# Transformer layer: gated linear and sparse attention, then gated feed-forward

A Trainium2 kernel in Tile, and a series of changes to it. Each change is traced through the code, then its result is given.

The kernel normalises a 256-token input, projects it, mixes it by gated linear attention and three-branch sparse attention, applies `w_out` with the residual, and runs a gated feed-forward in 11 column blocks. The large matmuls take fp32 operands split into two parts and accumulate in eight PSUM banks. In the feed-forward, `gate_up` forms a block's gate and up products, using seven products instead of eight for the pairs in `SEVENS`; `turn_act` transposes the activations into `hi` and `lo`, and `down` adds their product with `w_down` onto `h_sb`. `drive` interleaves side generators from `urgent` and `later` with the main ones, one step for each `pace` units of credit. The framework takes dependencies from the order in which the instructions are written and sets every semaphore, so a read must be written after the write that it needs.

## The inputs

The reference program's inputs, by name, type and shape:

~~~text
x: float32 [1, 256, 2048]
attn_norm_g: float32 [1, 2048]
w_in: float32 [1, 2048, 5672]
gla_conv_w: float32 [1, 4, 2048]
gla_gate_w2: float32 [1, 16, 512]
gla_gate_b: float32 [1, 512]
gla_norm_g: float32 [1, 256]
nsa_q_norm_g: float32 [1, 128]
nsa_kc_norm_g: float32 [1, 128]
nsa_ks_norm_g: float32 [1, 128]
nsa_kw_norm_g: float32 [1, 128]
cmp_k_pos: float32 [1, 32, 128]
cmp_k_w1: float32 [1, 4096, 128]
cmp_k_w2: float32 [1, 128, 128]
cmp_v_pos: float32 [1, 32, 128]
cmp_v_w1: float32 [1, 4096, 128]
cmp_v_w2: float32 [1, 128, 128]
w_out: float32 [1, 2048, 2048]
ffn_norm_g: float32 [1, 2048]
w_gate: float32 [1, 2048, 5632]
w_up: float32 [1, 2048, 5632]
w_down: float32 [1, 5632, 2048]
~~~

## The kernel

This version passes the check below.

~~~python
from contextlib import ExitStack, nullcontext
import concourse.bass as bass
import concourse.tile as tile
from concourse import mybir
from concourse._compat import with_exitstack
from concourse.masks import make_identity
F32 = mybir.dt.float32
F32R = mybir.dt.float32r
BF16 = mybir.dt.bfloat16
AF = mybir.ActivationFunctionType
ALU = mybir.AluOpType
AX = mybir.AxisListType
P = 128
S = 256
NT = S // P
D = 2048
KT = D // P
DFF = 5632
FB = 512
NFB = DFF // FB
EPS = 1e-6
NEG = -1e30
ISQ = 128.0 ** -0.5
NCMP = 15
TAU = 16.0
WARM = (3, 2, 1)
LINE = 256
LEVELS = (0, 1, 2, 4, 8, 16, 32, 64)
NLEV = len(LEVELS)
C_LR, C_GO, C_NQ, C_KC, C_KS, C_KW, C_NG = 2048, 2064, 3088, 4112, 4624, 5136, 5648
@with_exitstack
def kernel_body(
    ctx: ExitStack, tc: tile.TileContext, x, attn_norm_g, w_in, conv_w, gate_w2, gate_b, gla_norm_g,
    q_g, kc_g, ks_g, kw_g, k_pos, k_w1, k_w2, v_pos, v_w1, v_w2, w_out, ffn_norm_g, w_gate, w_up, w_down,
    out,
):
    nc = tc.nc
    act, mm = nc.scalar.activation, nc.tensor.matmul
    TT, TS, STT = nc.vector.tensor_tensor, nc.vector.tensor_scalar, nc.vector.scalar_tensor_tensor
    kp = ctx.enter_context(tc.tile_pool(name="kp", bufs=1))
    gp = ctx.enter_context(tc.tile_pool(name="gp", bufs=1))
    pp = ctx.enter_context(tc.tile_pool(name="pp", bufs=8, space=bass.MemoryType.PSUM))
    cp = tc.alloc_tile_pool(name="cp", bufs=1)
    s1p = tc.alloc_tile_pool(name="s1p", bufs=1)
    s2p = tc.alloc_tile_pool(name="s2p", bufs=1)
    wp = tc.alloc_tile_pool(name="wp", bufs=2)
    n_tiles = [0]
    def slot(pool, tag, bufs, align=None):
        def f(shape, dt=F32):
            n_tiles[0] += 1
            return pool.tile([P] + list(shape), dt, tag=tag, bufs=bufs, name=f"{tag}_{n_tiles[0]}", align_bytes=align)
        return f
    g4, g2, g1, small = slot(gp, "g4", 21, LINE), slot(s2p, "g2", 13), slot(s1p, "g1", 7), slot(s1p, "sm", 12)
    g4m = slot(s2p, "g4m", 2, LINE)
    def bank():
        n_tiles[0] += 1
        return pp.tile([P, 512], F32, tag="bank", name=f"bank_{n_tiles[0]}")
    def behind(op):
        return tc.issue_after(op.ins) if op is not None else nullcontext()
    def f32(t):
        return t.bitcast(F32)
    urgent, later = [], []
    def side():
        for queue in (urgent, later):
            while queue:
                try:
                    next(queue[0])
                    return
                except StopIteration:
                    queue.pop(0)
    def drain(queue):
        while queue:
            for _ in queue.pop(0):
                pass
    def drive(mains, pace):
        credit = 0.0
        for m in mains:
            for units in m:
                credit += units
                while credit >= pace:
                    side()
                    credit -= pace
    last = {}
    def weight(tag, nk, w, bufs, dt=F32R):
        n_tiles[0] += 1
        if tag == "raw":
            t = wp.tile([P, 4 * 536], dt, tag=tag, bufs=bufs, name=f"{tag}_{n_tiles[0]}")
            return t[:, :nk * w].rearrange("p (k w) -> p k w", w=w)
        line = LINE // 4
        t = wp.tile([P, 2, 9 * line], dt, tag=tag, bufs=bufs, name=f"{tag}_{n_tiles[0]}", align_bytes=LINE)
        return t[:, :nk, :w]
    def load(src, nk, w):
        r = weight("raw", nk, w, 3, F32)
        last["dma"] = nc.sync.dma_start(r, src)
        return r
    def split(r, nk, w, k0=0, fine=False):
        res = []
        for k in range(k0, nk, 2):
            h, o = weight("hi", 2, w, 4), weight("lo", 2, w, 4)
            for i, n in ((0, 1), (1, 1)) if fine else ((0, 2),):
                act(h[:, i:i + n], r[:, k + i:k + i + n], AF.Copy)
                TT(o[:, i:i + n], r[:, k + i:k + i + n], f32(h[:, i:i + n]), ALU.subtract)
            res += [(h[:, 0], o[:, 0]), (h[:, 1], o[:, 1])]
        return res
    def fetch(mat, k0, nk, c0, w):
        return load(mat[k0 * P:(k0 + nk) * P, c0:c0 + w].rearrange("(k p) w -> p k w", p=P), nk, w)
    xv = x.rearrange("(t p) d -> p t d", p=P)
    NQ = 4
    def load_x(q):
        xt = g4([NT, 512])
        nc.sync.dma_start(xt, xv[:, :, q * 512:(q + 1) * 512])
        return xt
    def small_loads():
        nc.sync.dma_start(rows[0:16, :], ffn_norm_g.rearrange("o (c p) -> (o c) p", p=P))
        for i, a in enumerate((q_g, kc_g, ks_g, kw_g)):
            nc.sync.dma_start(rows[16 + i:17 + i, :], a)
        nc.sync.dma_start(rows2[0:64, :], conv_w.rearrange("o i (c p) -> (o i c) p", p=P))
        nc.sync.dma_start(rows2[64:96, :], k_pos[0])
        nc.sync.dma_start(rows2[96:128, :], v_pos[0])
        nc.sync.dma_start(w2b[0:16, :], gate_w2[0])
        nc.sync.dma_start(w2b[16:17, :], gate_b)
        nc.sync.dma_start(gng, gla_norm_g.to_broadcast([P, 256]))
        nc.sync.dma_start(cw2[:, 0, :], k_w2[0])
        nc.sync.dma_start(cw2[:, 1, :], v_w2[0])
    wi = w_in[0]
    W0 = 528
    rows0, rows, rows2 = g1([P]), g1([P]), g1([P])
    w2b = cp.tile([17, 512], F32, name="w2b")
    gng = cp.tile([P, 256], F32, name="gng")
    cw2 = cp.tile([P, 2, P], F32, name="cw2")
    nc.sync.dma_start(rows0[0:16, :], attn_norm_g.rearrange("o (c p) -> (o c) p", p=P))
    x_sb, first = [g4([NT, 512])], [weight("raw", 4, W0, 3, F32)]
    for c in range(2):
        k = slice(2 * c, 2 * c + 2)
        nc.sync.dma_start(x_sb[0][:, :, c * 256:(c + 1) * 256], xv[:, :, c * 256:(c + 1) * 256])
        nc.sync.dma_start(first[0][:, k], wi[2 * c * P:(2 * c + 2) * P, C_LR:C_LR + W0].rearrange("(k p) w -> p k w", p=P))
    x_sb.append(load_x(1))
    first.append(fetch(wi, 4, 4, C_LR, W0))
    x_sb += [load_x(2), load_x(3)]
    warm = g1([2, P])
    nc.vector.memset(warm, 0.0)
    act(g1([P]), warm[:, 0, :], AF.Silu)
    wb = bank()
    def warm_up(n):
        for _ in range(n):
            mm(wb[:, :256], warm[:, 0, :], warm, start=True, stop=True)
    warm_up(WARM[0])
    ident = kp.tile([P, P], F32, name="ident")
    make_identity(nc, ident)
    mhalf = kp.tile([P, 16], F32, name="mhalf")
    nc.gpsimd.memset(mhalf, -0.5)
    def transpose(o, i, n=P):
        return nc.tensor.transpose(o, i, ident[:n, :n])
    def rsqrt_(o, i):
        nc.gpsimd.tensor_tensor(o, i, mhalf[:i.shape[0], :i.shape[1]], ALU.pow)
    cols = kp.tile([P, 164], F32, name="cols")
    pc = bank()
    have_rows = transpose(pc[:, 0:16], rows0[:16, :], 16)
    have_cols = nc.vector.tensor_copy(cols[:, 0:16], pc[:, 0:16])
    ag, fg, gains = cols[:, 0:16], cols[:, 16:32], cols[:, 32:36]
    cw = cols[:, 36:100].rearrange("p (i c) -> p i c", i=4)
    pos = cols[:, 100:164].rearrange("p (w j) -> p w j", w=2)
    kgain = cp.tile([P, 3], F32, name="kgain")
    def cols_rest():
        for _ in range(8):
            yield
        with behind(last["dma"]):
            small_loads()
        for _ in range(20):
            yield
        pc = bank()
        transpose(pc[:, 0:P], rows2)
        transpose(pc[:, P:P + 20], rows[:20, :], 20)
        nc.vector.tensor_copy(cols[:, 36:164], pc[:, 0:P])
        nc.vector.tensor_copy(cols[:, 16:36], pc[:, P:P + 20])
        TS(kgain, gains[:, 1:4], gains[:, 0:1], None, ALU.mult)
        TS(gng, gng, ISQ, None, ALU.mult)
    def flip(src, q, gcol, hi, lo):
        for pair in range(2):
            p = bank()
            for j in range(2):
                k = 2 * pair + j
                for t in range(NT):
                    last["t"] = transpose(p[:, j * S + t * P:j * S + (t + 1) * P], src[:, t, k * P:(k + 1) * P])
                yield
            for part in range(2):
                for j in range(2):
                    k = 2 * pair + j
                    g, v = gcol[:, 4 * q + k:4 * q + k + 1], p[:, j * S:(j + 1) * S]
                    if part == 0:
                        last["a"] = act(hi[:, k, :], v, AF.Copy, scale=g)
                    else:
                        STT(lo[:, k, :], v, g, f32(hi[:, k, :]), ALU.mult, ALU.subtract)
    def squares(src, q, ss):
        for t in range(NT):
            junk = g2([512])
            act(junk, src[:, t, :], AF.Square, accum_out=ss[:, t, q:q + 1])
    def rms(out, ss):
        ms = small([NT])
        nc.vector.tensor_reduce(ms, ss, AX.X, ALU.add)
        TS(ms, ms, 1.0 / D, EPS, ALU.mult, ALU.add)
        rsqrt_(out, ms)
    def chunk(banks, xh, xl, ws, first_, end, parts=((0, 512),), t_first=False, onto=False):
        order = [(k, t) for k in range(4) for t in range(NT)]
        if t_first:
            order.sort(key=lambda kt: kt[1])
        for k, t in order:
            wh, wl = ws[k]
            for i, (a, m) in enumerate(((xh, wh), (xh, wl), (xl, wh))):
                for (off, w), bk in zip(parts, banks):
                    last["mm"] = mm(
                        bk[t], a[:, k, t * P:(t + 1) * P], m[:, off:off + w],
                        start=(first_ and k == 0 and i == 0), stop=(end and k == 3 and i == 2), skip_group_check=onto)
                yield 2
    n_h, n_l = [], []
    def proj(c0, evac, parts=((0, 512),), start=None):
        w = parts[-1][0] + parts[-1][1]
        banks = [[bank()[:, :pw] for _ in range(NT)] for _, pw in parts]
        ws = start(0) if start else None
        for q in range(NQ):
            if not start:
                ws = split(fetch(wi, 4 * q, 4, c0, w), 4, w)
            for i, u in enumerate(chunk(banks, n_h[q], n_l[q], ws, q == 0, q == 3, parts)):
                yield u
                if start and i == 6 and q < 3:
                    with behind(last["mm"] if q == 0 else None):
                        nxt = start(q + 1)
            if start and q < 3:
                ws = nxt
        evac(banks)
    ssx = cp.tile([P, NT, NQ], F32, name="ssx")
    rx = cp.tile([P, NT], F32, name="rx")
    rx2 = cp.tile([P, NT], F32, name="rx2")
    def first_chunk(q):
        hi, lo = g4([4, S], F32R), g4([4, S], F32R)
        n_h.append(hi)
        n_l.append(lo)
        r = first[q] if q < 2 else fetch(wi, 4 * q, 4, C_LR, W0)
        turn = flip(x_sb[q], q, ag, hi, lo)
        next(turn)
        next(turn)
        if q == 0:
            with behind(last["t"]):
                warm_up(WARM[1])
        next(turn)
        with behind(have_cols if q == 0 else None), behind(last["a"]):
            res = split(r, 2, W0, fine=q == 0)
        for _ in turn:
            pass
        if q == 0:
            with behind(last["t"]):
                warm_up(WARM[2])
        with behind(last["a"]):
            res += split(r, 4, W0, 2)
            squares(x_sb[q], q, ssx)
        if q == 3:
            rms(rx, ssx)
            TT(rx2, rx, rx, ALU.mult)
            urgent.append(cols_rest())
        return res
    lrT = cp.tile([17, S], F32, name="lrT")
    nc.gpsimd.memset(lrT, 1.0)
    gout = [g4([NT, 512]) for _ in range(2)]
    def ev_go(b):
        def f(banks):
            if b == 0:
                lr = small([NT, 16])
                for t in range(NT):
                    TS(lr[:, t, :], banks[0][t][:, 0:16], rx[:, t:t + 1], None, ALU.mult)
            for t in range(NT):
                at = 0
                for bk in banks:
                    src = bk[t][:, 16:] if b == 0 and at == 0 else bk[t]
                    n = src.shape[1]
                    act(gout[b][:, t, at:at + n], src, AF.Silu, scale=rx[:, t:t + 1])
                    at += n
            if b == 0:
                later.append(gla_gate(lr))
        return f
    lmask = cp.tile([P, NLEV, P], F32, name="lmask")
    cneg = cp.tile([P, 2, P], BF16, name="cneg")
    identb = cp.tile([P, P], BF16, name="identb")
    mneg = cp.tile([P, NT, NCMP], F32, name="mneg")
    mone = cp.tile([P, NT, NCMP], F32, name="mone")
    def affine(ap, pattern, base, cm, fill=0.0):
        nc.gpsimd.affine_select(
            out=ap, in_=ap, pattern=pattern, compare_op=ALU.is_ge, fill=fill, base=base, channel_multiplier=cm)
    def constants():
        nc.gpsimd.memset(lmask, 1.0)
        for li, l in enumerate(LEVELS):
            if l == 0:
                affine(lmask[:, li, :], [[-1, P]], 0, 1)
                affine(lmask[:, li, :], [[1, P]], 0, -1)
                continue
            nb = P // (2 * l)
            v = lmask[:, li, :].rearrange("p (b h i) -> p b h i", h=2, i=l)
            nc.gpsimd.memset(v[:, :, 0, :], 0.0)
            affine(v[:, :, 1, :], [[-2 * l, nb], [0, l]], 0, 1)
            affine(v[:, :, 1, :], [[2 * l, nb], [0, l]], l - 1, -1)
        cnegf = g1([2, P])
        nc.gpsimd.memset(cnegf, 0.0)
        affine(cnegf, [[0, 2], [-1, P]], 0, 1, NEG)
        nc.vector.tensor_copy(cneg, cnegf)
        nc.vector.tensor_copy(identb, ident)
        nc.gpsimd.memset(mneg, 0.0)
        affine(mneg, [[P, NT], [-16, NCMP]], -31, 1, NEG)
        nc.gpsimd.memset(mone, 1.0)
        affine(mone, [[P, NT], [-16, NCMP]], -31, 1, 0.0)
    dec = {}
    def gla_gate(lr):
        dec["f"], dec["r"] = g4m([4, S]), g4m([4, S])
        nc.gpsimd.memset(dec["r"], 0.0)
        for _ in range(20):
            yield
        p = bank()
        for t in range(NT):
            transpose(p[:16, t * P:(t + 1) * P], lr[:, t, :])
        nc.vector.tensor_copy(lrT[:16, :], p[:16, :S])
        for _ in range(24):
            yield
        z, pz = dec["f"], []
        for i in range(2):
            pz.append(bank())
            for h in range(2):
                c = (2 * i + h) * P
                mm(pz[i][:, h * S:(h + 1) * S], w2b[:, c:c + P], lrT, start=True, stop=True)
                yield
        for i in range(2):
            act(z[:, 2 * i:2 * i + 2, :], pz[i], AF.Abs)
        yield
        act(z, z, AF.Exp, scale=-1.0)
        for _ in range(4):
            yield
        act(z, z, AF.Ln, bias=1.0)
        for i in range(2):
            zi = z[:, 2 * i:2 * i + 2, :]
            STT(zi, pz[i].rearrange("p (h s) -> p h s", h=2), 0.0, zi, ALU.min, ALU.subtract)
        yield
    qT, kT = g4([4, S]), g4([4, S])
    v_sb = [g4([1024]) for _ in range(NT)]
    def turn_pair(src, pair):
        p = bank()
        for j in range(2):
            for t in range(NT):
                c = (2 * pair + j) * P
                transpose(p[:, j * S + t * P:j * S + (t + 1) * P], src[:, t, c:c + P])
            yield
        return p.rearrange("p (j s) -> p j s", j=2)
    def scaled(banks):
        u = g4([NT, 512])
        for t in range(NT):
            act(u[:, t, :], banks[0][t], AF.Copy, scale=rx[:, t:t + 1])
        return u
    def conv(u, ct, dst):
        for _ in range(8):
            yield
        for pair in range(2):
            ps = yield from turn_pair(u, pair)
            y = g2([2, S])
            for c in range(2):
                ch = ct + 2 * pair + c
                TS(y[:, c, :], ps[:, c, :], cw[:, 3, ch:ch + 1], None, ALU.mult)
                for i in range(1, 4):
                    STT(y[:, c, i:], ps[:, c, :S - i], cw[:, 3 - i, ch:ch + 1], y[:, c, i:], ALU.mult, ALU.add)
            yield from dst(pair, y)
    def ev_conv(ct, dst):
        def f(banks):
            urgent.append(conv(scaled(banks), ct, dst))
        return f
    def to_qk(dst):
        def f(pair, y):
            act(dst[:, 2 * pair:2 * pair + 2, :], y, AF.Silu)
            yield
        return f
    def to_v(b):
        def f(pair, y):
            act(y, y, AF.Silu)
            c0 = (4 * b + 2 * pair) * P
            for _ in range(10):
                yield
            p = bank()
            for t in range(NT):
                for c in range(2):
                    transpose(p[:, t * S + c * P:t * S + (c + 1) * P], y[:, c, t * P:(t + 1) * P])
                yield
            for t in range(NT):
                nc.scalar.copy(v_sb[t][:, c0:c0 + 2 * P], p[:, t * S:(t + 1) * S])
        return f
    m_h, m_l = {}, {}
    def gla_decay(hp):
        e = dec[hp] = {}
        hs = slice(2 * hp, 2 * hp + 2)
        def cut(a, l):
            return a.rearrange("p h (n r i) -> p (h n) r i", r=2, i=l)
        f_, r_, q_, k_ = (a[:, hs, :] for a in (dec["f"], dec["r"], qT, kT))
        for l in LEVELS[1:]:
            e[l] = g2([2, S])
            f, r, q, k, ev = (cut(a, l) for a in (f_, r_, q_, k_, e[l]))
            n = f.shape[1]
            act(ev[:, :, 1, :], f[:, :, 1, :], AF.Exp, scale=1.0 / TAU)
            if l > 1:
                act(ev[:, :, 0, :], r[:, :, 0, :], AF.Exp, scale=1.0 / TAU)
            yield
            yield
            TT(r[:, :, 0, :], r[:, :, 0, :], f[:, :, 1, l - 1:l].to_broadcast([P, n, l]), ALU.add)
            TT(f[:, :, 1, :], f[:, :, 1, :], f[:, :, 0, l - 1:l].to_broadcast([P, n, l]), ALU.add)
            if l > 1:
                TT(ev[:, :, 0, :], ev[:, :, 0, :], k[:, :, 0, :], ALU.mult)
            else:
                nc.vector.tensor_copy(ev[:, :, 0, :], k[:, :, 0, :])
            TT(ev[:, :, 1, :], ev[:, :, 1, :], q[:, :, 1, :], ALU.mult)
            yield
            yield
        off = e["off"] = g2([2, S])
        for b, (a, m) in enumerate(((r_, k_), (f_, q_))):
            tb = slice(b * P, (b + 1) * P)
            act(off[:, :, tb], a[:, :, tb], AF.Exp, scale=1.0 / TAU)
            TT(off[:, :, tb], off[:, :, tb], m[:, :, tb], ALU.mult)
        yield
    def gla_scores(h, b, res):
        tb = slice(b * P, (b + 1) * P)
        e, sc = dec[h // 2], g1([P])
        nc.gpsimd.memset(sc, 0.0)
        for part in (LEVELS[4:], LEVELS[:4]):
            p, at = bank(), 0
            todo = []
            for l in part:
                if l == 0:
                    u, w, o, n = kT[:, h, tb], qT[:, h, tb], p[:, at:at + P], P
                    todo.append((sc, lmask[:, 0, :], o))
                else:
                    u = e[l][:, h % 2, tb]
                    w, so, mk = (a.rearrange("p (n r i) -> p n r i", r=2, i=l)[:, :, 1, :]
                                 for a in (u, sc, lmask[:, LEVELS.index(l), :]))
                    o, n = p[:, at:at + P // 2].rearrange("p (n i) -> p n i", i=l), P // 2
                    todo.append((so, mk, o))
                mm(o, u, w, start=True, stop=True)
                at += n
                yield
            for t in todo:
                nc.vector.copy_predicated(t[0], t[1].bitcast(mybir.dt.uint32), t[2])
        res["s"] = sc
    def gla_out(h, r0, r1):
        pof = bank()
        off = dec[h // 2]["off"][:, h % 2, :]
        mm(pof[:, 0:P], off[:, 0:P], off[:, P:], start=True, stop=True)
        yield
        sof = g1([P])
        act(sof, pof[:, 0:P], AF.Copy)
        ve = slice(h * 256, (h + 1) * 256)
        po = bank()
        mm(po[:, 0:256], r0["s"], v_sb[0][:, ve], start=True, stop=True)
        yield
        mm(po[:, 256:512], r1["s"], v_sb[1][:, ve], start=True, stop=False)
        yield
        mm(po[:, 256:512], sof, v_sb[0][:, ve], start=False, stop=True)
        yield
        ss = small([NT])
        for t in range(NT):
            junk = g1([256])
            act(junk, po[:, t * 256:(t + 1) * 256], AF.Square, accum_out=ss[:, t:t + 1])
        ro = small([NT])
        TS(ro, ss, ISQ * ISQ / 256, EPS, ALU.mult, ALU.add)
        rsqrt_(ro, ro)
        y = g2([NT, 256])
        gv = slice((h % 2) * 256, (h % 2 + 1) * 256)
        for t in range(NT):
            STT(y[:, t, :], po[:, t * 256:(t + 1) * 256], ro[:, t:t + 1], gng, ALU.mult, ALU.mult)
            TT(y[:, t, :], y[:, t, :], gout[h // 2][:, t, gv], ALU.mult)
        urgent.append(gla_turn(h, y))
    def gla_turn(h, y):
        for _ in range(20):
            yield
        if h % 2 == 0:
            m_h[h // 2], m_l[h // 2] = g4([4, S], F32R), g4([4, S], F32R)
        p = bank()
        for j in range(2):
            for t in range(NT):
                transpose(p[:, j * S + t * P:j * S + (t + 1) * P], y[:, t, j * P:(j + 1) * P])
            yield
        put_mix(h // 2, slice(2 * (h % 2), 2 * (h % 2) + 2), slice(0, S), p.rearrange("p (j s) -> p j s", j=2))
    def in_parts(hi, lo, ps):
        act(hi, ps, AF.Copy)
        TT(lo, ps, f32(hi), ALU.subtract)
    def put_mix(i, js, ts, ps):
        in_parts(m_h[i][:, js, ts], m_l[i][:, js, ts], ps)
    def gla_mix():
        units = [(h, b) for h in range(4) for b in range(NT)]
        res = {u: {} for u in units}
        yield from gla_decay(0)
        nxt = iter(())
        for i, (h, b) in enumerate(units):
            if i == 1:
                nxt = gla_decay(1)
            if i == 4:
                yield from nxt
            for _ in gla_scores(h, b, res[h, b]):
                yield
                next(nxt, None)
            if b == 0 and h > 0:
                yield from gla_out(h - 1, res[h - 1, 0], res[h - 1, 1])
        for _ in range(7):
            yield
        yield from gla_out(3, res[3, 0], res[3, 1])
    st = {}
    def ev_kc(banks):
        urgent.append(turn_kc(scaled(banks)))
    def turn_kc(u):
        for _ in range(8):
            yield
        st["uT"] = g4([2, 2, S])
        for pair in range(2):
            ps = yield from turn_pair(u, pair)
            nc.scalar.copy(st["uT"][:, pair], ps)
        later.insert(1 if later else 0, compress())
    def ev_kv(br):
        def f(banks):
            if br == 0:
                for name, shape in (("kh", [2, 2, S]), ("kl", [2, 2, S]), ("vh", [2, NT, S]), ("vl", [2, NT, S])):
                    st[name] = g4(shape, F32R)
            if br == 1:
                gate = st["gate"] = cp.tile([P, NT, 24], F32, name="gate")
            for t in range(NT):
                pv = banks[0][t][:, S:] if br == 0 else banks[1][t][:, :S]
                vh = st["vh"][:, br, t, :]
                act(vh, pv, AF.Copy, scale=rx[:, t:t + 1])
                STT(st["vl"][:, br, t, :], pv, rx[:, t:t + 1], f32(vh), ALU.mult, ALU.subtract)
                key_norm(br, t, banks[0][t])
                if br == 1:
                    gt = small([24])
                    TS(gt, banks[1][t][:, S:], rx[:, t:t + 1], -1.0, ALU.mult, ALU.mult)
                    TS(gt, gt, 80.0, None, ALU.min)
                    act(gt, gt, AF.Exp)
                    TS(gt, gt, 1.0, None, ALU.add)
                    nc.vector.reciprocal(gate[:, t, :], gt)
        return f
    def key_norm(br, t, ps):
        ss = small([2])
        for h in range(2):
            junk = g1([P])
            act(junk, ps[:, h * P:(h + 1) * P], AF.Square, accum_out=ss[:, h:h + 1])
        rk = small([2])
        TS(rk, ss, rx2[:, t:t + 1], 1.0 / 128, ALU.mult, ALU.mult)
        TS(rk, rk, EPS, None, ALU.add)
        rsqrt_(rk, rk)
        TS(rk, rk, rx[:, t:t + 1], None, ALU.mult)
        kk = g1([2, P])
        for h in range(2):
            TS(kk[:, h, :], ps[:, h * P:(h + 1) * P], rk[:, h:h + 1], None, ALU.mult)
        urgent.append(key_turn(br, t, kk))
    def key_turn(br, t, kk):
        for _ in range(12):
            yield
        p = bank()
        for h in range(2):
            transpose(p[:, h * P:(h + 1) * P], kk[:, h, :])
        yield
        g, pv = kgain[:, 1 + br:2 + br], p[:, :S].rearrange("p (h s) -> p h s", h=2)
        kh, kl = (st[name][:, br, :, t * P:(t + 1) * P] for name in ("kh", "kl"))
        act(kh, pv, AF.Copy, scale=g)
        STT(kl, pv, g, f32(kh), ALU.mult, ALU.subtract)
    kcm = cp.tile([P, 2 * NCMP], F32, name="kcm")
    vcm = [cp.tile([P, 2, P], F32R, name=f"vcm{i}") for i in range(2)]
    N2 = 2 * NCMP
    def compress():
        uT = st["uT"]
        for t in vcm:
            nc.gpsimd.memset(f32(t), 0.0)
        for w, w1 in enumerate((k_w1, v_w1)):
            ph = bank()
            nc.vector.memset(ph[:, :P], 0.0)
            for half in range(2):
                j0 = 16 * half
                r = load(w1[0, half * 2048:(half + 1) * 2048, :].rearrange("(j p) h -> p j h", p=P), 16, P)
                blk = g2([16, 2, NCMP])
                for h in range(2):
                    u = uT[:, w, h, j0:j0 + 240].rearrange("p (n j) -> p j n", j=16)
                    TT(blk[:, :, h, :], u, pos[:, w, j0:j0 + 16].unsqueeze(2).to_broadcast([P, 16, NCMP]), ALU.add)
                for _ in range(9):
                    yield
                for j in range(16):
                    g = 32 * (j % 4)
                    mm(ph[g:g + N2, :P], blk[:, j].rearrange("p h n -> p (h n)"), r[:, j, :], start=(half == 0 and j < 4),
                       stop=(half == 1 and j >= 12), tile_position=(0, g), skip_group_check=True)
                    if j % 16 == 15:
                        yield
            hs = g1([P])
            nc.vector.tensor_copy(hs, ph[:, :P])
            for _ in range(6):
                yield
            pt = bank()
            transpose(pt[:, :P], hs)
            hid = g1([32])
            nc.vector.tensor_reduce(hid, pt[:, :P].rearrange("p (g m) -> p m g", g=4), AX.X, ALU.add)
            act(hid, hid, AF.Silu)
            for _ in range(5):
                yield
            pk = bank()
            if w == 0:
                mm(pk[:N2, :P], hid[:, :N2], cw2[:, 0, :], start=True, stop=True)
                ss = small([1])
                junk = g1([P])
                act(junk[:N2], pk[:N2, :P], AF.Square, accum_out=ss[:N2])
                TS(ss[:N2], ss[:N2], 1.0 / 128, EPS, ALU.mult, ALU.add)
                rk = small([1])
                rsqrt_(rk[:N2], ss[:N2])
                kk = g1([P])
                TS(kk[:N2], pk[:N2, :P], rk[:N2], None, ALU.mult)
                for _ in range(25):
                    yield
                pt = bank()
                transpose(pt[:, :N2], kk[:N2, :], N2)
                TS(kcm, pt[:, :N2], kgain[:, 0:1], None, ALU.mult)
            else:
                for h in range(2):
                    mm(pk[:NCMP, h * P:(h + 1) * P], hid[:, h * NCMP:(h + 1) * NCMP], cw2[:, 1, :], start=True, stop=True)
                in_parts(vcm[0][:NCMP], vcm[1][:NCMP], pk[:NCMP, :S].rearrange("p (h d) -> p h d", h=2))
            yield
    nq, sc = {}, {}
    def ev_nq(kv):
        def f(banks):
            ss = small([NT, 4])
            q = g4([NT, 512])
            for t in range(NT):
                for j in range(4):
                    junk = g1([P])
                    act(junk, banks[0][t][:, j * P:(j + 1) * P], AF.Square, accum_out=ss[:, t, j:j + 1])
                nc.vector.tensor_copy(q[:, t, :], banks[0][t])
            s_ = sc[kv] = cp.tile([P, NT, 4], F32, name=f"sc{kv}")
            for t in range(NT):
                TS(s_[:, t, :], ss[:, t, :], rx2[:, t:t + 1], 1.0 / 128, ALU.mult, ALU.mult)
            TS(s_, s_, EPS, None, ALU.add)
            rsqrt_(s_.rearrange("p t h -> p (t h)"), s_.rearrange("p t h -> p (t h)"))
            for t in range(NT):
                TS(s_[:, t, :], s_[:, t, :], rx[:, t:t + 1], ISQ, ALU.mult, ALU.mult)
            urgent.append(turn_q(kv, q))
        return f
    def turn_q(kv, q):
        for _ in range(11):
            yield
        qf, qh, ql = g4([4, S]), g4([4, S], F32R), g4([4, S], F32R)
        for pair in range(2):
            js = slice(2 * pair, 2 * pair + 2)
            ps = yield from turn_pair(q, pair)
            in_parts(qh[:, js], ql[:, js], ps)
            nc.scalar.copy(qf[:, js], ps)
        nq[kv] = qf, qh, ql
    def nsa_scores(kv, t, res):
        ns, tb = (t + 1) * P, slice(t * P, (t + 1) * P)
        scv = sc[kv][:, t, :]
        qf, qh, ql = (a[:, :, tb] for a in nq[kv])
        kh, kl = (st[name][:, :, kv, :ns] for name in ("kh", "kl"))
        gv = st["gate"][:, t, 12 * kv:12 * kv + 12].rearrange("p (h b) -> p b h", b=3)
        pr = [g4([2, 2, ns]) for _ in range(2)] if t else [g4([4, 2, ns])]
        pr = [pr[j // 2][:, j % 2] if t else pr[0][:, j] for j in range(4)]
        mxs, nb, sums = small([4, 2]), small([4, 2]), small([4, 2])
        pc_ = bank()
        for j in range(4):
            p = bank()
            sv = p[:, :2 * ns].rearrange("p (b s) -> p b s", b=2)
            for i, (a, b) in enumerate(((qh, kh), (qh, kl), (ql, kh))):
                mm(sv, a[:, j], b, start=(i == 0), stop=False, skip_group_check=True)
                yield
            mm(sv[:, :, t * P:], identb, cneg, start=False, stop=True, skip_group_check=True)
            mm(pc_[:, j * NCMP:(j + 1) * NCMP], qf[:, j], kcm[:, kv * NCMP:(kv + 1) * NCMP],
               start=True, stop=True)
            yield
            nc.vector.tensor_reduce(mxs[:, j, :], sv, AX.X, ALU.max)
            TS(nb[:, j, :], mxs[:, j, :], scv[:, j:j + 1], -1.0, ALU.mult, ALU.mult)
            for b in range(2):
                act(pr[j][:, b, :], sv[:, b, :], AF.Exp, bias=nb[:, j, b:b + 1], scale=scv[:, j:j + 1],
                    accum_out=sums[:, j, b:b + 1])
        cpad = g2([4, P])
        nc.gpsimd.memset(cpad, 0.0)
        c = cpad[:, :, :NCMP]
        TT(c, pc_[:, :4 * NCMP].rearrange("p (h n) -> p h n", h=4), scv.unsqueeze(2).to_broadcast([P, 4, NCMP]), ALU.mult)
        TT(c, c, mneg[:, t, :].unsqueeze(1).to_broadcast([P, 4, NCMP]), ALU.add)
        mx = small([4])
        nc.vector.tensor_reduce(mx, c, AX.X, ALU.max)
        TT(c, c, mx.unsqueeze(2).to_broadcast([P, 4, NCMP]), ALU.subtract)
        act(c, c, AF.Exp)
        sm = small([4])
        nc.vector.tensor_reduce(sm, c, AX.X, ALU.add)
        nc.vector.reciprocal(sm, sm)
        TT(sm, sm, gv[:, 0, :], ALU.mult)
        TT(c, c, mone[:, t, :].unsqueeze(1).to_broadcast([P, 4, NCMP]), ALU.mult)
        TT(c, c, sm.unsqueeze(2).to_broadcast([P, 4, NCMP]), ALU.mult)
        rs = small([4, 2])
        nc.vector.reciprocal(rs, sums)
        TT(rs, rs, gv[:, 1:3, :].rearrange("p b h -> p h b"), ALU.mult)
        for j in range(4):
            for b in range(2):
                TS(pr[j][:, b, :], pr[j][:, b, :], rs[:, j, b:b + 1], None, ALU.mult)
        res.update(pr=pr, c=cpad)
    def nsa_out(kv, t, res):
        pr, c, tb = res["pr"], res["c"], slice(t * P, (t + 1) * P)
        if t == 0:
            m_h[2 + kv], m_l[2 + kv] = g4([4, S], F32R), g4([4, S], F32R)
        todo = [None] + [(b, s_) for b in range(2) for s_ in range(t + 1)]
        pts = []
        def turn(i):
            pt = bank()
            for j in range(4):
                src = pr[j][:, todo[i][0], todo[i][1] * P:(todo[i][1] + 1) * P] if i else c[:, j, :]
                transpose(pt[:, j * P:(j + 1) * P], src)
                if j % 2:
                    yield
            pts.append((g2([512], F32R), g2([512], F32R)))
            in_parts(*pts[i], pt)
        po = bank()
        yield from turn(0)
        for i, at in enumerate(todo):
            if i + 1 < len(todo):
                yield from turn(i + 1)
            vh, vl = (st[v][:, at[0], at[1], kv * P:(kv + 1) * P] for v in ("vh", "vl")) if i else (v[:, kv, :] for v in vcm)
            for j, (v, p) in enumerate(((vh, pts[i][0]), (vh, pts[i][1]), (vl, pts[i][0]))):
                mm(po, v, p, start=(i == 0 and j == 0), stop=(i == len(todo) - 1 and j == 2))
                yield
        put_mix(2 + kv, slice(0, 4), tb, po.rearrange("p (j s) -> p j s", j=4))
    def nsa_mix():
        tiles = [(kv, t) for kv in range(2) for t in range(NT)]
        res = {u: {} for u in tiles}
        def ready(u):
            while u[0] not in nq:
                yield
        for i, u in enumerate(tiles):
            yield from ready(u)
            yield from nsa_scores(*u, res[u])
            if i:
                yield from nsa_out(*tiles[i - 1], res[tiles[i - 1]])
        for _ in range(2):
            yield
        yield from nsa_out(*tiles[-1], res[tiles[-1]])
    h_sb = []
    hT_h, hT_l = [], []
    ssh = kp.tile([P, NT, NQ], F32, name="ssh")
    hscale, hback = kp.tile([P, NT], F32, name="hscale"), kp.tile([P, NT], F32, name="hback")
    def w_out_half(half):
        for n in range(4):
            banks = [bank() for _ in range(NT)]
            for c in range(2):
                i = 2 * half + c
                ws = split(fetch(w_out[0], 4 * i, 4, n * 512, 512), 4, 512)
                yield from chunk([banks], m_h[i], m_l[i], ws, c == 0, c == 1)
            for t in range(NT):
                TT(h_sb[n][:, t, :], banks[t], h_sb[n][:, t, :], ALU.add)
            if half:
                hi, lo = g4([4, S], F32R), g4([4, S], F32R)
                hT_h.append(hi)
                hT_l.append(lo)
                urgent.append(turn_h(n, hi, lo))
    SEVENS = [(0, 2, 4), (0, 2, 4, 5)] + [(0, 1, 2, 3, 4, 5, 6)] * 9
    EARLY = (0, 2, 4, 5)
    LATE = {0: (1, 3, 6)}
    OLD = (1, 3)
    ORDERS = [OLD + (0, 5, 2, 4, 6, 7), (0, 1, 2, 3, 4, 6, 5, 7)] + [(0, 1, 2, 3, 4, 5, 6, 7)] * 9
    forms = {}
    turned = set()
    def pair_forms(pair, v):
        f = g2([4, P])
        forms[pair] = None
        a0, a1, b0, b1 = v[:, 0, :P], v[:, 0, P:], v[:, 1, :P], v[:, 1, P:]
        TT(f[:, 0], b1, a1, ALU.subtract)
        TT(f[:, 1], f[:, 0], b0, ALU.subtract)
        TT(f[:, 2], b0, b1, ALU.subtract)
        TT(f[:, 3], a0, f[:, 1], ALU.add)
        r = forms[pair] = g4([2, 4, P], F32R)
        in_parts(r[:, 0], r[:, 1], f)
    def turn_h(n, hi, lo):
        for _ in range(4 if n < 3 else 0):
            yield
        squares(h_sb[n], n, ssh)
        if n == 0:
            TS(hback, ssh[:, :, 0], 1.0 / 512, EPS, ALU.mult, ALU.add)
            rsqrt_(hscale, hback)
            TT(hback, hback, hscale, ALU.mult)
        hs = g4([NT, 512])
        for t in range(NT):
            act(hs[:, t, :], h_sb[n][:, t, :], AF.Copy, scale=hscale[:, t:t + 1])
        for pair in range(2):
            p = bank()
            for j in range(2):
                k = 2 * pair + j
                for t in range(NT):
                    transpose(p[:, j * S + t * P:j * S + (t + 1) * P], hs[:, t, k * P:(k + 1) * P])
                yield
            v = g2([2, S])
            for j in range(2):
                k = 2 * pair + j
                g = fg[:, 4 * n + k:4 * n + k + 1]
                act(v[:, j, :], p[:, j * S:(j + 1) * S], AF.Copy, scale=g)
            ks = slice(2 * pair, 2 * pair + 2)
            in_parts(hi[:, ks, :], lo[:, ks, :], v)
            turned.update((4 * n + 2 * pair, 4 * n + 2 * pair + 1))
            if 2 * n + pair in EARLY:
                pair_forms(2 * n + pair, v)
    def late_forms(pair):
        k = 2 * pair % 4
        v = g2([2, S])
        TT(v, *(f32(x[pair // 2][:, k:k + 2, :]) for x in (hT_h, hT_l)), ALU.add)
        pair_forms(pair, v)
    rf = kp.tile([P, NT], F32, name="rf")
    fw = {}
    def ffn_pools():
        nonlocal g2, small
        for pool in (wp, s2p, s1p, cp):
            pool.release()
        fr = ctx.enter_context(tc.tile_pool(name="fr", bufs=1, reuse_waits="tile"))
        fs = ctx.enter_context(tc.tile_pool(name="fs", bufs=1, reuse_waits="tile"))
        fp = ctx.enter_context(tc.tile_pool(name="fp", bufs=1, reuse_waits="tile"))
        fw["raw"], fw["two"] = slot(fr, "fraw", 4, LINE), slot(fp, "ftwo", 4, LINE)
        g2, small = slot(fs, "f2", 4), slot(fs, "fm", 4)
        fw["sum"] = slot(fs, "fsum", 4, LINE)
    def load4(parts):
        r, at = fw["raw"]([4, 512]) if fw else weight("raw", 4, 512, 3, F32), 0
        for mat, k0, nk, c0 in parts:
            nc.sync.dma_start(r[:, at:at + nk], rows_of(mat, k0, nk, c0))
            at += nk
        return r
    def rows_of(mat, k0, nk, c0):
        return mat[k0 * P:(k0 + nk) * P, c0:c0 + 512].rearrange("(k p) w -> p k w", p=P)
    def two_parts():
        w = fw["two"]([2, 4, 512], F32R)
        return w[:, 0], w[:, 1]
    def parts_of(src):
        if not fw:
            return split(src, 4, 512)
        n = src.shape[1]
        hi, lo = two_parts()
        in_parts(hi[:, :n], lo[:, :n], src)
        return [(hi[:, k], lo[:, k]) for k in range(n)]
    def gate_up(fb, aTs, before):
        banks = {}
        def product(q, a, w, k):
            if q not in banks:
                banks[q] = bank()
                new = True
            else:
                new = False
            for i, (x, m) in enumerate(((a[0], w[k][0]), (a[0], w[k][1]), (a[1], w[k][0]))):
                todo[q] -= 1
                mm(banks[q], x, m, start=new and i == 0, stop=todo[q] == 0, skip_group_check=q == 8 and seeded)
        def tokens(k, t):
            assert k in turned
            return tuple(x[k // 4][:, k % 4, t * P:(t + 1) * P] for x in (hT_h, hT_l))
        order, sevens = ORDERS[fb], SEVENS[fb]
        last7 = max(sevens, key=order.index)
        seeded = all(pair in sevens for pair in order[:order.index(last7)])
        todo = dict.fromkeys((1, 5, 6, 7), 3 * len(sevens))
        todo.update(dict.fromkeys((2, 3, 4), 3 * len(sevens) + 6 * (8 - len(sevens))))
        todo[8] = 6 * (8 - len(sevens))
        for at, pair in enumerate(order):
            if fb == 0 and at == len(OLD):
                ffn_pools()
            a, b = 2 * pair, 2 * pair + 1
            if pair in sevens:
                r = load4([(w_gate[0], a, 2, fb * FB), (w_up[0], a, 2, fb * FB)])
                w = parts_of(r[:, 0:3])
                s1, s2 = fw["sum"]([2, 512]), fw["sum"]([2, 512])
                TT(s1, r[:, 1:3], r[:, 3:4].to_broadcast([P, 2, 512]), ALU.add)
                TT(s2[:, 0], s1[:, 1], r[:, 1], ALU.add)
                TT(s2[:, 1], s2[:, 0], r[:, 0], ALU.add)
                f = [tuple(forms[pair][:, i, j] for i in range(2)) for j in range(4)]
                product(1, tokens(b, 0), w, 1)
                yield 2
                product(2, tokens(a, 0), w, 0)
                yield 2
                product(3, f[3], w, 2)
                yield 2
                hi_, lo_ = two_parts()
                in_parts(hi_[:, 0:2], lo_[:, 0:2], s1)
                in_parts(hi_[:, 2:4], lo_[:, 2:4], s2)
                w = [(hi_[:, k], lo_[:, k]) for k in range(4)]
                for q, x, k in ((5, f[0], 0), (7, f[2], 1), (6, f[1], 2), (4, tokens(a, 1), 3)):
                    product(q, x, w, k)
                    yield 2
            else:
                w = parts_of(load4([(w_gate[0], a, 2, fb * FB), (w_up[0], a, 2, fb * FB)]))
                for q, t, m in ((2, 0, 0), (3, 0, 1), (4, 1, 0), (8, 1, 1)):
                    for j in range(2):
                        product(q, tokens(a + j, t), w, 2 * m + j)
                        yield 2
            if before is not None and (at == 0 if seeded else pair == last7):
                urgent.append(before)
            if pair == last7:
                q1, q7u, q5u, q57u = (g2([512]) for _ in range(4))
                act(q1, banks[1], AF.Copy)
                TT(q7u, banks[6], q1, ALU.add)
                TT(q5u, banks[5], q7u, ALU.subtract)
                TT(q7u, banks[7], q7u, ALU.add)
                TT(q57u, banks[5], q7u, ALU.subtract)
                if seeded:
                    banks[8] = bank()
                    nc.scalar.copy(banks[8], q57u)
        if fb == 0:
            drain(urgent)
            rms(rf, ssh)
            TT(rf, rf, hback, ALU.mult)
        gs = []
        for t, (g, gq, u_, uq) in enumerate(((q1, 2, q5u, 3), (q7u, 4, q57u, 8))):
            TT(g, banks[gq], g, ALU.add)
            act(g, g, AF.Silu, scale=rf[:, t:t + 1])
            if uq == 8 and seeded:
                u_ = banks[8]
            else:
                TT(u_, banks[uq], u_, ALU.add)
            STT(g, u_, rf[:, t:t + 1], g, ALU.mult, ALU.mult)
            gs.append(g)
        turns[fb] = turn_act(gs, aTs, 6 if fb else 0)
    turns = {}
    def turn_act(gs, aTs, gap):
        hi, lo = g4([4, S], F32R), g4([4, S], F32R)
        aTs.append((hi, lo))
        for t in range(NT):
            ts = slice(t * P, (t + 1) * P)
            p = bank()
            for j in range(4):
                mm(p[:, j * P:(j + 1) * P], gs[t][:, j * P:(j + 1) * P], ident, is_transpose=True,
                   start=(j == 0), stop=(j == 3), skip_group_check=True)
                if j % 2:
                    yield
            pv = p.rearrange("p (j s) -> p j s", j=4)
            in_parts(hi[:, :, ts], lo[:, :, ts], pv)
            for _ in range(gap if t == 0 else 0):
                yield
    def down(f0, aTs, last):
        todo = list(LATE.get(f0, ()))
        for m in range(2):
            banks = [[bank() for _ in range(NT)] for _ in range(2)]
            for i in range(2):
                for t in range(NT):
                    nc.scalar.copy(banks[i][t], h_sb[2 * m + i][:, t, :])
            for f, (ah, al) in enumerate(aTs):
                end = f == len(aTs) - 1
                for i, n in enumerate((2 * m, 2 * m + 1)):
                    ws = parts_of(load4([(w_down[0], 4 * (f0 + f), 4, n * 512)]))
                    yield from chunk([banks[i]], ah, al, ws, False, end, t_first=last and end, onto=True)
                    if todo:
                        late_forms(todo.pop(0))
                    if not end:
                        continue
                    for t in range(NT):
                        if not last:
                            nc.scalar.copy(h_sb[n][:, t, :], banks[i][t])
                            continue
                        for c in range(0, 512, 256):
                            cs = slice(c, c + 256)
                            (nc.vector.tensor_copy if c else nc.scalar.copy)(h_sb[n][:, t, cs], banks[i][t][:, cs])
                            nc.sync.dma_start(out[t * P:(t + 1) * P, n * 512 + c:n * 512 + c + 256], h_sb[n][:, t, cs])
    drive([proj(C_LR, ev_go(0), ((0, 256), (256, 272)), first_chunk)], 2)
    constants()
    drive([proj(C_GO + 512, ev_go(1)), proj(0, ev_conv(0, to_qk(qT))), proj(512, ev_conv(4, to_qk(kT))),
           proj(1024, ev_conv(8, to_v(0))), proj(1536, ev_conv(12, to_v(1)))], 1.5)
    later.append(gla_mix())
    drive([proj(C_KC, ev_kc), proj(C_KS, ev_kv(0)),
           proj(C_KW, ev_kv(1), ((0, 256), (256, 280))), proj(C_NQ, ev_nq(0))], 2.5)
    later.append(nsa_mix())
    drive([proj(C_NQ + 512, ev_nq(1))], 2.5)
    h_sb += [load_x(q) for q in range(NQ)]
    drive([w_out_half(0)], 2)
    drain(urgent)
    drain(later)
    drive([w_out_half(1)], 6)
    acts = []
    for f in range(NFB):
        drive([gate_up(f, acts, turns.get(f - 1))], 2 if f == 0 else 3)
        drain(urgent)
        if f == NFB - 1:
            urgent.append(turns[f])
        if f:
            drive([down(f - 1, acts[f - 1:f], False)], 3)
    drive([down(NFB - 1, acts[NFB - 1:], True)], 3)
_INS = ['x', 'attn_norm_g', 'w_in', 'gla_conv_w', 'gla_gate_w2', 'gla_gate_b', 'gla_norm_g', 'nsa_q_norm_g',
        'nsa_kc_norm_g', 'nsa_ks_norm_g', 'nsa_kw_norm_g', 'cmp_k_pos', 'cmp_k_w1', 'cmp_k_w2', 'cmp_v_pos',
        'cmp_v_w1', 'cmp_v_w2', 'w_out', 'ffn_norm_g', 'w_gate', 'w_up', 'w_down']
def kernel(**inputs):
    import numpy as _np
    import concourse.bacc as _bacc
    import concourse.tile as _tile
    from concourse import mybir as _mybir
    from concourse.bass_utils import run_bass_kernel_spmd as _run
    nc = _bacc.Bacc("TRN2", target_bir_lowering=False, num_devices=1)
    arrays, args = {}, []
    for name in _INS:
        a = _np.ascontiguousarray(inputs[name])
        if name == 'x':
            a = a.reshape(S, D)
        arrays[f"in_{name}_dram"] = a
        args.append(nc.dram_tensor(f"in_{name}_dram", a.shape, _mybir.dt.from_np(a.dtype), kind="ExternalInput").ap())
    args.append(nc.dram_tensor("out_0_dram", (S, D), _mybir.dt.float32, kind="ExternalOutput").ap())
    with _tile.TileContext(nc) as tc:
        kernel_body(tc, *args)
    r = _run(nc, [arrays], core_ids=[0])
    return r.results[0]["out_0_dram"].reshape(1, S, D)
~~~

## The check

Each version is built for the chip and then run in the instruction-level simulator with its race detector on. The run must end, and the outputs must be finite and agree with the reference within bounds. A version can fail by a data race (a PSUM bank conflict among them), a semaphore race, a deadlock, NaN or inf, wrong values, a read of memory that it has not written, or a refusal by the build. The simulator fills memory that was never written with NaN and refuses most reads of bytes that still belong to an earlier tile. Tile gives a tile its slot at its first write; tiles of one tag take their slots in the order in which the code first writes them, while other ready work may be reordered; a deadlock over slots is found when the kernel is built.

## Change 1, to the kernel above

~~~diff
--- before.py
+++ after.py
@@ -750,6 +750,7 @@
                 hT_l.append(lo)
                 urgent.append(turn_h(n, hi, lo))
     SEVENS = [(0, 2, 4), (0, 2, 4, 5)] + [(0, 1, 2, 3, 4, 5, 6)] * 9
+    ADDED = [(), ()] + [(0, 3, 6)] * 9
     EARLY = (0, 2, 4, 5)
     LATE = {0: (1, 3, 6)}
     OLD = (1, 3)
@@ -810,7 +811,7 @@
         fp = ctx.enter_context(tc.tile_pool(name="fp", bufs=1, reuse_waits="tile"))
         fw["raw"], fw["two"] = slot(fr, "fraw", 4, LINE), slot(fp, "ftwo", 4, LINE)
         g2, small = slot(fs, "f2", 4), slot(fs, "fm", 4)
-        fw["sum"] = slot(fs, "fsum", 4, LINE)
+        fw["sum"], fw["added"] = slot(fs, "fsum", 3, LINE), slot(fs, "fadd", 1, LINE)
     def load4(parts):
         r, at = fw["raw"]([4, 512]) if fw else weight("raw", 4, 512, 3, F32), 0
         for mat, k0, nk, c0 in parts:
@@ -819,6 +820,13 @@
         return r
     def rows_of(mat, k0, nk, c0):
         return mat[k0 * P:(k0 + nk) * P, c0:c0 + 512].rearrange("(k p) w -> p k w", p=P)
+    def added_sums(a, c0):
+        s = fw["added"]([2, 512])
+        gb, ua, ub = (rows_of(m[0], k, 1, c0) for m, k in ((w_gate, a + 1), (w_up, a), (w_up, a + 1)))
+        nc.gpsimd.dma_start(s[:, 0:1], gb)
+        nc.gpsimd.dma_start(s[:, 1:2], ua)
+        nc.gpsimd.dma_start(s, ub.to_broadcast([P, 2, 512]), accum_op=ALU.add)
+        return s
     def two_parts():
         w = fw["two"]([2, 4, 512], F32R)
         return w[:, 0], w[:, 1]
@@ -854,10 +862,15 @@
                 ffn_pools()
             a, b = 2 * pair, 2 * pair + 1
             if pair in sevens:
-                r = load4([(w_gate[0], a, 2, fb * FB), (w_up[0], a, 2, fb * FB)])
+                added = pair in ADDED[fb]
+                if added:
+                    s1 = added_sums(a, fb * FB)
+                r = load4([(w_gate[0], a, 2, fb * FB), (w_up[0], a, 1 if added else 2, fb * FB)])
                 w = parts_of(r[:, 0:3])
-                s1, s2 = fw["sum"]([2, 512]), fw["sum"]([2, 512])
-                TT(s1, r[:, 1:3], r[:, 3:4].to_broadcast([P, 2, 512]), ALU.add)
+                if not added:
+                    s1 = fw["sum"]([2, 512])
+                    TT(s1, r[:, 1:3], r[:, 3:4].to_broadcast([P, 2, 512]), ALU.add)
+                s2 = fw["sum"]([2, 512])
                 TT(s2[:, 0], s1[:, 1], r[:, 1], ALU.add)
                 TT(s2[:, 1], s2[:, 0], r[:, 0], ALU.add)
                 f = [tuple(forms[pair][:, i, j] for i in range(2)) for j in range(4)]
@@ -906,9 +919,9 @@
                 TT(u_, banks[uq], u_, ALU.add)
             STT(g, u_, rf[:, t:t + 1], g, ALU.mult, ALU.mult)
             gs.append(g)
-        turns[fb] = turn_act(gs, aTs, 6 if fb else 0)
+        turns[fb] = turn_act(gs, aTs)
     turns = {}
-    def turn_act(gs, aTs, gap):
+    def turn_act(gs, aTs):
         hi, lo = g4([4, S], F32R), g4([4, S], F32R)
         aTs.append((hi, lo))
         for t in range(NT):
@@ -921,7 +934,7 @@
                     yield
             pv = p.rearrange("p (j s) -> p j s", j=4)
             in_parts(hi[:, :, ts], lo[:, :, ts], pv)
-            for _ in range(gap if t == 0 else 0):
+            for _ in range(6 if t == 0 else 0):
                 yield
     def down(f0, aTs, last):
         todo = list(LATE.get(f0, ()))
~~~

For three pairs in blocks 2 and later the change forms `s1` with GPSIMD DMAs, the last accumulating, in one `fadd` slot; `fsum` drops to three slots, and `turn_act` always pauses six yields. Two things are to be checked: whether the accumulating DMA in `added_sums` runs after both plain writes of `s`, and whether the `f2` and bank slots can be granted in block 1 with that pause.

`added_sums` issues three GPSIMD DMAs. Two write `s[:, 0:1]` and `s[:, 1:2]`; the third, with `accum_op=ALU.add`, covers all of `s`, naming each destination element once and repeating only its source. It overlaps both earlier writes, so the framework makes it wait for both completions. The Trainium skill (DMA: Bandwidth & Descriptors) requires that wait, because a shared queue does not order two DMAs. The readers of `s` belong to its own pair, so the one `fadd` slot is released for the next; the readers of an `fsum` tile belong to its own pair too, so three slots turn over.

In block 1 the eight accumulators fill all banks up to `last7`, and block 0's two `gs` hold two of four `f2` slots. `q1` and `q7u` take the other two. `act(q1, banks[1], AF.Copy)` and `TT(q7u, banks[6], q1, ALU.add)` release two banks, enough for both `p`. The transposes of half 0 then free a slot for `q5u`, those of half 1 one for `q57u`, and neither reads these tiles.

The pause only moves half 1 to `drain(urgent)`, still ahead of `down`; every slot is granted.

Verdict: it passes the check.

Result: the version passed the check.

## Change 2, on top of change 1

~~~diff
--- before.py
+++ after.py
@@ -934,8 +934,6 @@
                     yield
             pv = p.rearrange("p (j s) -> p j s", j=4)
             in_parts(hi[:, :, ts], lo[:, :, ts], pv)
-            for _ in range(6 if t == 0 else 0):
-                yield
     def down(f0, aTs, last):
         todo = list(LATE.get(f0, ()))
         for m in range(2):
@@ -977,7 +975,6 @@
     acts = []
     for f in range(NFB):
         drive([gate_up(f, acts, turns.get(f - 1))], 2 if f == 0 else 3)
-        drain(urgent)
         if f == NFB - 1:
             urgent.append(turns[f])
         if f:
~~~

The change removes the six-yield pause from `turn_act` and the `drain(urgent)` that followed each `gate_up`. Two things are to be checked: whether `turn_act` of block 0 has written both token halves of `hi` and `lo` before `down(0, ...)` reads them, and whether the last block's `turn_act` finishes during the preceding `down`, before `acts[NFB - 1:]` is used.

In block 1 `seeded` is false, so `urgent.append(before)` comes after pair 5, the `last7` of `ORDERS[1]`. The seven pairs up to there make 52 yields of 2; at pace 3 that is 34 side steps with a credit of 2. Pair 7 adds 16 units, and 18 units give six steps. Without the pause `turn_act` yields four times and writes its second `in_parts` in its fifth step. Both token halves are written before the `chunk` of `down(0, ...)` reads them. In blocks 2 to 10 `before` is queued after pair 0, with 34 steps left for the same five.

`turns[10]` is appended just before `drive([down(f - 1, acts[f - 1:f], False)], 3)`. That `down` runs four chunks of eight yields, 64 units, hence 21 steps, and five are needed. The first of them appends `(hi, lo)` to `acts`. `acts[NFB - 1:]` is evaluated after that drive, so it holds one complete pair, and the last `down` reads only written bytes.

Verdict: it passes the check.

Result: the version passed the check.

## Change 3, on top of change 1

~~~diff
--- before.py
+++ after.py
@@ -977,7 +977,6 @@
     acts = []
     for f in range(NFB):
         drive([gate_up(f, acts, turns.get(f - 1))], 2 if f == 0 else 3)
-        drain(urgent)
         if f == NFB - 1:
             urgent.append(turns[f])
         if f:
~~~

The change removes the `drain(urgent)` after each `gate_up` and keeps the six-yield pause in `turn_act` for every block. Two things are to be checked: whether the last block's `turn_act` finishes during the `down` that precedes its use, and whether the side steps left in block 1 after `last7` let block 0's `turn_act` write all of `hi` and `lo` before `down(0, ...)` reads them.

With the pause `turn_act` yields ten times: two in half 0, six in the pause, two in half 1; its last `in_parts` is written in an eleventh step. `turns[10]` is appended before the `down` of block 9, whose four chunks of eight yields give 64 units and, at pace 3, 21 steps. Eleven fit, so the last block's tiles are complete before use.

In block 1 `before` is queued after pair 5, when 52 yields of 2 have left a credit of 2. Pair 7 adds 16 units, which makes six steps. Steps 1 and 2 write the transposes of half 0, step 3 its `in_parts`, and steps 3 to 6 spend four of the six pauses. Tokens 128 to 255 of `hi` and `lo` are unwritten when `gate_up` ends.

`down(0, ...)` starts with zero credit. Its `chunk` issues k = 0, t = 0 and yields 2, too little for a step, then issues t = 1, which reads `a[:, k, t * P:(t + 1) * P]` of `hi`. Those bytes still belong to the `g4` slot's earlier tile; a chip would multiply stale data.

Verdict: it reads memory that it has not written, or goes out of bounds.

Result: the version read memory that it had not written, or went out of bounds.

~~~text
RuntimeError: Attempt to read data for sbuf tensor g4_826_4713 (id: 680) accessed memory that's potentially conflicting with
  - g4_544_3184 (line 51, id: 464)
~~~

## Change 4, on top of change 1

~~~diff
--- before.py
+++ after.py
@@ -862,15 +862,10 @@
                 ffn_pools()
             a, b = 2 * pair, 2 * pair + 1
             if pair in sevens:
-                added = pair in ADDED[fb]
-                if added:
-                    s1 = added_sums(a, fb * FB)
-                r = load4([(w_gate[0], a, 2, fb * FB), (w_up[0], a, 1 if added else 2, fb * FB)])
+                r = load4([(w_gate[0], a, 2, fb * FB), (w_up[0], a, 2, fb * FB)])
                 w = parts_of(r[:, 0:3])
-                if not added:
-                    s1 = fw["sum"]([2, 512])
-                    TT(s1, r[:, 1:3], r[:, 3:4].to_broadcast([P, 2, 512]), ALU.add)
-                s2 = fw["sum"]([2, 512])
+                s1, s2 = fw["sum"]([2, 512]), fw["sum"]([2, 512])
+                TT(s1, r[:, 1:3], r[:, 3:4].to_broadcast([P, 2, 512]), ALU.add)
                 TT(s2[:, 0], s1[:, 1], r[:, 1], ALU.add)
                 TT(s2[:, 1], s2[:, 0], r[:, 0], ALU.add)
                 f = [tuple(forms[pair][:, i, j] for i in range(2)) for j in range(4)]
~~~

The change returns every pair in `sevens` to loading four weight rows and forming `s1` on the Vector engine, leaving `added_sums` and `fw["added"]` uncalled. Two things are to be checked: whether three `fsum` slots suffice for `s1` and `s2` of successive pairs without a circular wait, and whether `r[:, 3:4]` is loaded for every pair whose `s1` reads it.

Each pair in `sevens` now writes `s1` and then `s2` in the `fsum` tag. A pair holds two of three slots; the next pair's `s1` takes the third, and its `s2` waits for the earlier `s1`. That `s1` is read by `TT(s2[:, 0], s1[:, 1], r[:, 1], ALU.add)` and by `in_parts(hi_[:, 0:2], lo_[:, 0:2], s1)`. Both need only tiles of their own pair: its `r`, its `s2` and an `ftwo` tile. The `ftwo` tag has four slots at two per pair, so that tile waits only for matmuls of an earlier pair or of an earlier `down`. Each of these waits points backwards and no circle closes.

`load4([(w_gate[0], a, 2, fb * FB), (w_up[0], a, 2, fb * FB)])` starts with `at` 0, fills `r[:, 0:2]`, moves `at` to 2 and fills `r[:, 2:4]`. Row 3 is therefore the second `w_up` row, which `r[:, 3:4].to_broadcast([P, 2, 512])` adds to rows 1 and 2. The same call serves every pair in `sevens` in all 11 blocks, and the framework orders the read after both DMAs. `s1` has the same terms as before.

Verdict: it passes the check.

Result: the version passed the check.

## Change 5, to the kernel above

~~~diff
--- before.py
+++ after.py
@@ -921,8 +921,6 @@
                     yield
             pv = p.rearrange("p (j s) -> p j s", j=4)
             in_parts(hi[:, :, ts], lo[:, :, ts], pv)
-            for _ in range(gap if t == 0 else 0):
-                yield
     def down(f0, aTs, last):
         todo = list(LATE.get(f0, ()))
         for m in range(2):
@@ -964,7 +962,6 @@
     acts = []
     for f in range(NFB):
         drive([gate_up(f, acts, turns.get(f - 1))], 2 if f == 0 else 3)
-        drain(urgent)
         if f == NFB - 1:
             urgent.append(turns[f])
         if f:
~~~

The change deletes the pause loop in `turn_act`, leaving its `gap` argument unused, and the `drain(urgent)` after each `gate_up`. Two things are to be checked: whether the side steps after `last7` in block 1 complete block 0's `turn_act` before `down(0, ...)` reads `hi` and `lo`, and whether both banks `p` of one `turn_act` can be granted while `gate_up` holds its accumulators.

`turns[0]` is queued after pair 5 of block 1, once 52 yields of 2 have been made; at pace 3 the credit left is 2. Pair 7 yields eight times, so 18 units give six side steps. `turn_act` now has four yields and ends in its fifth step with the `in_parts` of half 1. All of `hi` and `lo` is written before `down(0, ...)` reads it.

In block 1 eight accumulators hold the eight banks up to `last7`. `act(q1, banks[1], AF.Copy)` and `TT(q7u, banks[6], q1, ALU.add)` need only the two `f2` slots that block 0's `gs` leave free, and they release two banks for the two `p`.

In blocks 2 to 10 `seeded` holds, and `before` is queued after pair 0, when accumulators 1 to 7 hold seven banks. The eighth serves `p` of half 0; its `in_parts` releases it for half 1. Their `hi` and `lo` join 19 other `g4` tiles, 21 in all. The five steps end before pair 6, where `banks[8] = bank()` stands, so that bank is written after both `p`.

Verdict: it passes the check.

Result: the version passed the check.

## Change 6, to the kernel above

~~~diff
--- before.py
+++ after.py
@@ -749,11 +749,11 @@
                 hT_h.append(hi)
                 hT_l.append(lo)
                 urgent.append(turn_h(n, hi, lo))
-    SEVENS = [(0, 2, 4), (0, 2, 4, 5)] + [(0, 1, 2, 3, 4, 5, 6)] * 9
+    SEVENS = [(0, 2, 4), (0, 2, 4, 5)] + [(0, 1, 2, 3, 4, 5) for f in range(2, NFB)]
     EARLY = (0, 2, 4, 5)
-    LATE = {0: (1, 3, 6)}
+    LATE = {0: (1, 3)}
     OLD = (1, 3)
-    ORDERS = [OLD + (0, 5, 2, 4, 6, 7), (0, 1, 2, 3, 4, 6, 5, 7)] + [(0, 1, 2, 3, 4, 5, 6, 7)] * 9
+    ORDERS = [OLD + (0, 5, 2, 4, 6, 7), (0, 1, 2, 3, 4, 6, 5, 7)] + [(0, 1, 2, 6, 3, 4, 5, 7)] * 9
     forms = {}
     turned = set()
     def pair_forms(pair, v):
@@ -777,6 +777,8 @@
         hs = g4([NT, 512])
         for t in range(NT):
             act(hs[:, t, :], h_sb[n][:, t, :], AF.Copy, scale=hscale[:, t:t + 1])
+        for _ in range(0 if n else 2):
+            yield
         for pair in range(2):
             p = bank()
             for j in range(2):
~~~

The change makes pair 6 an ordinary pair in blocks 2 and later, reorders those blocks, shortens `LATE`, and adds two yields to the first `turn_h`. Two things are to be checked: whether every `tokens` index is in `turned`, and every `turn_h` is past its old-pool tiles, when block 0 needs it, and whether `q5u` and `q57u` can get `f2` slots when `before` is queued at `last7`.

In `w_out_half(1)` 16 side steps follow the first `urgent.append(turn_h(n, hi, lo))`. The first `turn_h` now yields ten times and ends in step 11, which also starts the second; step 16 leaves that one with two of its eight yields. Block 0 takes one step per yield. `turned` holds 2 and 3 before pair 1, and 6 and 7 arrive in the third step of its eight. The third `turn_h` ends in step 11 of block 0 and the fourth in step 15, while `ffn_pools()` runs after 16. So all 16 indices are in `turned`, and no `turn_h` is left holding an old-pool tile.

In blocks 2 and later `order[:order.index(last7)]` contains pair 6, so `seeded` is false and `before` is queued at pair 5. `q1` and `q7u` take the two `f2` slots beside the old `gs`. Reading `banks[1]` and `banks[6]` releases two banks for `p`. The transposes of half 0 free a slot for `q5u`, those of half 1 one for `q57u`; neither needs these tiles. `drain(urgent)` finishes half 1 before `down`.

Verdict: it passes the check.

Result: the version passed the check.

## Change 7, on top of change 5

~~~diff
--- before.py
+++ after.py
@@ -900,15 +900,12 @@
         for t, (g, gq, u_, uq) in enumerate(((q1, 2, q5u, 3), (q7u, 4, q57u, 8))):
             TT(g, banks[gq], g, ALU.add)
             act(g, g, AF.Silu, scale=rf[:, t:t + 1])
-            if uq == 8 and seeded:
-                u_ = banks[8]
-            else:
-                TT(u_, banks[uq], u_, ALU.add)
+            TT(u_, banks[uq], u_, ALU.add)
             STT(g, u_, rf[:, t:t + 1], g, ALU.mult, ALU.mult)
             gs.append(g)
-        turns[fb] = turn_act(gs, aTs, 6 if fb else 0)
+        turns[fb] = turn_act(gs, aTs)
     turns = {}
-    def turn_act(gs, aTs, gap):
+    def turn_act(gs, aTs):
         hi, lo = g4([4, S], F32R), g4([4, S], F32R)
         aTs.append((hi, lo))
         for t in range(NT):
~~~

The change drops the unused `gap` argument of `turn_act` and makes the end of `gate_up` add `banks[uq]` to `u_` in every block, seeded or not. Two things are to be checked: whether the only call of `turn_act` matches its new signature, and whether `q57u` enters the second token half's up sum exactly once in blocks where `banks[8]` was seeded from it.

The call is `turns[fb] = turn_act(gs, aTs)` and the definition `def turn_act(gs, aTs):`, two arguments on each side. The body no longer reads `gap`, so this part builds.

In blocks 2 to 10 `SEVENS` holds pairs 0 to 6 and `ORDERS` runs from 0 to 7, so `seeded` is true. At pair 6 `nc.scalar.copy(banks[8], q57u)` writes `q57u` into the bank. The slot was last filled by the PE over all 512 columns, as an accumulator or as `p`, so its written bits are set; the Trainium skill (PSUM — Partial Sum Buffer) states that a ScalarE write leaves them alone. `product(8, ...)` in pair 7 finds key 8 present, so `new` is False and all six matmuls add. The bank ends as `q57u` plus the products.

The closing loop then runs `TT(u_, banks[uq], u_, ALU.add)` with `u_` equal to `q57u` and `uq` equal to 8, so `q57u` enters twice. The up sum of tokens 128 to 255 is wrong in nine of eleven blocks, and `down` carries it into `out`.

Verdict: it gives wrong values.

Result: the version gave wrong values.

~~~text
output 0 (1, 256, 2048): relative error 5.949e-01 (under 2e-2 is asked for); farthest at (0, 231, 667): -1164.9285888671875 for -612.7196044921875
~~~

## Change 8, to the kernel above

~~~diff
--- before.py
+++ after.py
@@ -964,7 +964,6 @@
     acts = []
     for f in range(NFB):
         drive([gate_up(f, acts, turns.get(f - 1))], 2 if f == 0 else 3)
-        drain(urgent)
         if f == NFB - 1:
             urgent.append(turns[f])
         if f:
~~~

The change removes the `drain(urgent)` after each `gate_up` and keeps the pause of `6 if fb else 0` in `turn_act`. Two things are to be checked: whether block 0's `turn_act` finishes in the side steps of block 1 after `last7`, before `down(0, ...)` reads `hi` and `lo`, and whether each later `turn_act` finishes, pause included, before the `down` that reads its tiles.

`turns[0]` is made by `turn_act(gs, aTs, 6 if fb else 0)` with `fb` 0, so its gap is 0: four yields, and the last `in_parts` in the fifth step. It is queued after pair 5 of block 1, where 52 yields of 2 at pace 3 leave a credit of 2. Pair 7 adds 16 units, hence six steps. All of `hi` and `lo` is written one step before the block runs out, ahead of the first `chunk` of `down(0, ...)`.

From block 1 on the gap is 6, so a `turn_act` yields ten times and ends in its eleventh step. In blocks 2 to 10 `seeded` is true and `before` is queued after pair 0, when 14 units have left a credit of 2. Pairs 1 to 6 make 42 yields and pair 7 eight; 102 units give 34 steps, more than eleven. `turns[10]` is appended before the `down` of block 9, whose 32 yields give 64 units and 21 steps. Each generator is exhausted before the `down` that reads its tiles begins.

Verdict: it passes the check.

Result: the version passed the check.
